# A change to a kernel

A Trainium2 kernel in Tile. Each change is traced through the code before it is run; then its result is given, and at the end why.

## The inputs

From the reference program:

~~~python
D_MODEL = 1024
BATCH = 1
SEQ = 512
DEPTH = 2
DEC_BATCH = 1
DEC_SEQ = 32
PAST_LEN = 128
CHUNK = 64
N_MEM = 256
BRANCH = 2 * D_MODEL
MIX_W = 3 * D_MODEL // 2
MEM_W = D_MODEL // 2
MEM_HEADS = 4
MEM_HD = MEM_W // MEM_HEADS
RW_HD = 64
RW_HEADS = MIX_W // RW_HD
LORA = 64
RW_PROJ = 3 * MIX_W + 2 * LORA
RW_IN = RW_PROJ + MEM_W + BRANCH
DF_HD = 64
DF_HEADS = MIX_W // (2 * DF_HD)
DF_VD = 2 * DF_HD
DF_IN = 3 * MIX_W + MEM_W + BRANCH
Q_BLOCK = 128
N_RWKV = (DEPTH + 1) // 2
N_DIFF = DEPTH // 2
EPS = 1e-6
GN_EPS = 64e-5
NEG_INF = -1e30
kernel_name = 'hybrid_rwkv7_diffattn_stream_step'
~~~

The reference program's inputs, by name, type and shape:

~~~text
x_prompt: float32 [1, 512, 1024]
mem_prompt: float32 [1, 256, 1024]
x_sample: float32 [1, 32, 1024]
state_rwkv: float32 [1, 1, 24, 64, 64]
state_shift: float32 [1, 1, 4736]
cache_k: float32 [1, 1, 128, 12, 128]
cache_v: float32 [1, 1, 128, 12, 128]
cache_mem_k: float32 [2, 1, 256, 4, 128]
cache_mem_v: float32 [2, 1, 256, 4, 128]
norm_w: float32 [2, 1024]
mem_norm_w: float32 [2, 1024]
w_mem_k: float32 [2, 1024, 512]
w_mem_v: float32 [2, 1024, 512]
w_out: float32 [2, 2048, 1024]
final_norm_w: float32 [1024]
rw_in: float32 [1, 1024, 7296]
rw_mu: float32 [1, 4736]
rw_w0: float32 [1, 1536]
rw_w_up: float32 [1, 64, 1536]
rw_a0: float32 [1, 1536]
rw_a_up: float32 [1, 64, 1536]
rw_k_k: float32 [1, 1536]
rw_k_a: float32 [1, 1536]
rw_r_k: float32 [1, 24, 64]
rw_ln_w: float32 [1, 1536]
rw_ln_b: float32 [1, 1536]
df_in: float32 [1, 1024, 7168]
df_lq1: float32 [1, 64]
df_lk1: float32 [1, 64]
df_lq2: float32 [1, 64]
df_lk2: float32 [1, 64]
df_subln: float32 [1, 128]
~~~

## The kernel

This version passes the check below. Parts that the changes do not touch are left out, as marked.

~~~python
import math
from contextlib import ExitStack
from itertools import chain, islice
import concourse.bass as bass
import concourse.tile as tile
from concourse import mybir
from concourse.masks import make_identity
F32 = mybir.dt.float32
F32R = mybir.dt.float32r
BF16 = mybir.dt.bfloat16
I32 = mybir.dt.int32
AF = mybir.ActivationFunctionType
ALU = mybir.AluOpType
AX = mybir.AxisListType
P = 128
# ... lines 16 to 18 left out
TS = 32
# ... lines 20 to 24 left out
NMEM = 256
# ... lines 26 to 87 left out
ZW = 9 * P
class Queue:
    def __init__(self, trunk, engine):
        self.trunk, self.engine, self.last = trunk, engine, None
# ... lines 92 to 94 left out
class Trunk:
# ... lines 96 to 128 left out
    def columns(self, par, name, pool=None, tag="m"):
        src, n = par
        out = self.c.tile([P, n], F32, name=name)
        ps = (pool or self.psm).tile([P, 512], F32, tag=tag, name="ps_par")
# ... lines 133 to 159 left out
    def consts_rwkv(self, c):
        nc, a = self.nc, self.a
        mk = c.tile([P, 2, P], BF16, name="mk")
        self.mk = mk
        nc.gpsimd.memset(mk[:], 1.0)
        for par in range(2):
            for half in range(2):
                strict = (half == 1) if par == 0 else (half == 0)
                for rb in (0, 64):
                    v = mk[rb : rb + 64, par, half * 64 : half * 64 + 64]
# ... lines 170 to 199 left out
        for at, w in ((64, 1.0), (96, -2.0), (98, 1.0), (100, 1.0)):
# ... lines 201 to 213 left out
        for t in self.zr[:2] + [self.bk]:
# ... lines 215 to 232 left out
    def weights(self, src, c0):
# ... lines 234 to 236 left out
        for fn, _ in todo:
            fn()
        return w
    def used(self):
        if self.early:
            w, todo = self.split(self.early.pop(0))
            for fn, _ in todo:
# ... lines 244 to 247 left out
    def split(self, raw):
# ... lines 249 to 251 left out
        for q in range(2):
            k = slice(q * KT // 2, (q + 1) * KT // 2)
# ... lines 254 to 260 left out
    def until(self, fn):
        while any(f is fn for f, _ in self.later):
# ... lines 263 to 274 left out
    def gemm(self, blocks, xs, evac, cols=T, parts=2):
# ... lines 276 to 278 left out
        for s in range(parts):
            ps = self.psg.tile([P, 512], F32, tag="g", name="ps_g")
            out = ps[:, :h]
            v = slice(s * h, s * h + h)
# ... lines 283 to 291 left out
    def steps(self, w, evac):
        for v in (slice(0, TH), slice(TH, T)):
            if len(self.open) > 1:
                self.until(self.open.pop(0))
            ps = self.psg.tile([P, 512], F32, tag="g", name="ps_g")
# ... lines 297 to 306 left out
    def inputs(self):
# ... lines 308 to 310 left out
        with ExitStack() as ctx:
# ... lines 312 to 317 left out
            wm += [self.zr[i // 2][:, i % 2 * 512 : i % 2 * 512 + 512] for i in range(4)]
            def memory(c):
                for i in range(2):
                    f = slice(c * D // 2, c * D // 2 + D // 2)
# ... lines 322 to 361 left out
            pk = [self.psg.tile([P, 512], F32, tag="g", name="ps_g") for _ in range(3)]
            pk.append(self.psx.tile([P, 512], F32, tag="x", name="ps_x"))
# ... lines 364 to 367 left out
            def turn(k):
                ps = ps_mt[k] = self.psm.tile([P, 512], F32, tag="m", name="ps_mt")
# ... lines 370 to 428 left out
            roots(slice(0, 5))
# ... lines 430 to 434 left out
            ps = self.psm.tile([P, 512], F32, tag="m", name="ps_rb")
# ... lines 436 to 442 left out
            roots(slice(5, 7))
# ... lines 444 to 450 left out
            ps = self.psm.tile([P, 512], F32, tag="m", name="ps_ts")
# ... lines 452 to 468 left out
            self.first36 = [self.psg.tile([P, 512], F32, tag="g", name="ps_g") for _ in range(2)]
            for k in range(KT):
                if k < KT - 1:
                    normed(k + 1)
                for t, x in ((hi, self.hh), (hi, self.hl), (lo, self.hh)):
                    for ps, v in zip(self.first36, (slice(0, TH), slice(TH, T))):
# ... lines 475 to 478 left out
                if k > 2 and k < 7:
                    self.mem_out(0, 0, k - 3, tk[k - 3], out, self.psm, "m")
# ... lines 481 to 488 left out
    def memory(self, m):
        mh, ml = self.mem_tiles()
        for k in range(0, KT, 2):
            f = slice(k, k + 2)
# ... lines 493 to 495 left out
    def shifted(self, j, tag, bufs, w=None):
# ... lines 497 to 516 left out
        if w is None:
            if j == NPROJ - 1:
                for ps, v in zip(self.first36, (slice(0, TH), slice(TH, T))):
# ... lines 520 to 528 left out
    def lora_in(self):
# ... lines 530 to 533 left out
        for q, t in enumerate(self.lora):
            h, l = slice(64 * q, 64 * q + 64), slice(64 - 64 * q, 128 - 64 * q)
# ... lines 536 to 539 left out
    def load_up(self, pr):
        self.up = up = self.rp.tile([P, 2, P], F32, tag="r4", name="up", bufs=1)
        for q, n in enumerate(("rw_w_up", "rw_a_up")):
            for rows in (slice(0, 64), slice(64, P)):
# ... lines 544 to 548 left out
    def rw_prep(self, st, rkv):
# ... lines 550 to 560 left out
        for q in range(2):
            h = slice(64 * q, 64 * q + 64)
            self.ve.tensor_tensor(uz[h, q, :], up[h, q, :], uh[h, q, :].bitcast(F32), ALU.subtract)
        yield
        pss = self.psm.tile([P, 512], F32, tag="m", name="ps_ss")
# ... lines 566 to 572 left out
        pss = self.psm.tile([P, 4, 32], F32, tag="m", name="ps_s4")
# ... lines 574 to 577 left out
        def turned(q, s, dst, bias):
            h = slice(s * TH, s * TH + TH)
            ps = self.psm.tile([P, 512], F32, tag="m", name="ps_wa")
# ... lines 581 to 588 left out
        ch = lambda t: t[:, : 8 * 65].rearrange("p (c w) -> p c w", w=65)
        cum = p.tile([P, CW], F32, tag="cum", name="cum", bufs=1)
        self.ve.memset(cum[:].rearrange("p (c w) -> p c w", w=65)[:, :, 0:1], 0.0)
        self.ae.activation(ch(cum[:])[:, :, 1:], th[:, :TP].rearrange("p (c w) -> p c w", w=64), AF.Copy, bias=1.0)
        self.ae.activation(cum[:, 521:CU], th[:, TP:], AF.Copy, bias=1.0)
        yield
        turned(1, 0, ta, self.ha0)
        yield
        turned(1, 1, ta, self.ha0)
        if pr + 1 < NPAIR:
            self.load_up(pr + 1)
        yield
        self.ve.tensor_tensor_scan(cum[:, :CU], self.smask[:, :CU], cum[:, :CU], 0.0, ALU.mult, ALU.add)
        yield
        rr = self.rr
        if pr > 2:
            self.split_roots()
        yield
        de = p.tile([P, CW], F32, tag="de", name="de", bufs=1)
        di = cum
        self.ae.activation(de[:, :CU], cum[:, :CU], AF.Exp, scale=-KAPPA)
        self.ae.activation(di[:, :CU], cum[:, :CU], AF.Exp, scale=KAPPA)
        yield
        pst = self.psx.tile([P, 512], F32, tag="x", name="ps_rt")
        self.te.transpose(pst[:, :P], rr[:].bitcast(F32), self.ident[:])
        r4 = p.tile([P, P], F32R, tag="uh", name="r4", bufs=1)
        self.ae.copy(r4[:], pst[:, :P])
        yield
        st["dl"] = dl = self.rb.tile([P, 9], F32, tag="dl", name="dl", bufs=4)
        self.ve.tensor_copy(dl[:, :8], ch(de[:])[:, :, 64])
        self.ve.tensor_copy(dl[:, 8:9], de[:, CU - 1 : CU])
        st["zr"] = zr = self.zr[pr % 3]
        bk = self.bk
        ch4 = lambda t: t[:, : 8 * 65].rearrange("p (i a w) -> p i a w", a=2, w=65)
        tok = lambda t: t[:, :TP].rearrange("p (i a w) -> p i a w", a=2, w=64)
        quad = lambda t: t[:, :1024].rearrange("p (i q w) -> p i q w", q=4, w=64)
        def decayed(dst, z, x, d, o):
            q = quad(dst[:])
            ov = q[:, :, 1:3, :] if z else q[:, :, 0:4:3, :]
            self.ve.tensor_tensor(ov, tok(x[:]), ch4(d[:])[:, :, :, o : o + 64], ALU.mult)
            so = 1024 + 64 if z else 1024
            self.ve.tensor_tensor(dst[:, so : so + 32], x[:, TP:], d[:, 520 + o : 552 + o], ALU.mult)
        yield
        r = rkv["r"]()
        decayed(zr, 0, r, de, 1)
        yield
        nk = p.tile([P, T], F32, tag="nk", name="nk", bufs=1)
        for q, c0, n in ((0, 0, TP), (1, TP, TS)):
            psb = (self.psx if q else self.psm).tile([P, 512], F32, tag="x" if q else "m", name="ps_b")
            for i in range(4) if q == 0 else (4,):
                m = P if i < 4 else TS
                self.te.matmul(psb[:, i % 4 * P : i % 4 * P + m], self.hs4[:, i, :], r4[:, P - m :], start=True, stop=True)
            self.ve.scalar_tensor_tensor(nk[:, c0 : c0 + n], k[:, c0 : c0 + n], col(self.nkk), psb[:, :n],
                                         ALU.mult, ALU.mult)
        yield
        kf = p.tile([P, T], F32, tag="tmp", name="kf", bufs=2)
        self.ae.activation(kf[:], ta[:], AF.Identity, bias=col(self.omka), scale=col(self.ka2))
        yield
        na = p.tile([P, T], F32, tag="tmp", name="na", bufs=2)
        self.ae.activation(na[:], ta[:], AF.Copy, bias=-0.5, scale=-0.5)
        decayed(zr, 1, nk, de, 0)
        yield
        k2 = k
        spare = nc.gpsimd if pr > 2 else self.ve
        self.ve.tensor_tensor(k2[:], k[:], kf[:], ALU.mult)
        yield
        ba = p.tile([P, T], F32, tag="ta", name="ba", bufs=1)
        self.ve.tensor_tensor(ba[:], nk[:], na[:], ALU.mult)
        yield
        decayed(bk, 1, ba, di, 1)
        yield
        decayed(bk, 0, k2, di, 1)
        st["at"] = at = self.at[pr % 3]
        mk = self.mk[:].rearrange("p a (f c) -> p (a f) c", f=2)
        for q in range(2):
            yield
            ps = [self.psm.tile([P, 4, 2, 64], F32, tag="m", name="ps_at") for _ in range(2)]
            for j in range(4):
                c, i, a = 4 * q + j, j // 2, j % 2
                for h in range(2):
# ... lines 669 to 674 stand in the diff
                    mk.unsqueeze(2).to_broadcast([P, 4, 2, 64]), ALU.mult)
            if q == 0:
                yield
                rkk = p.tile([P, T], F32, tag="tmp", name="rkk", bufs=2)
# ... lines 679 to 692 stand in the diff
                o = (64 if e == 0 else 0) + 32 * b
                n = (e * 2 + b) * 8
                self.se.dma_start(sc1[n : n + 8].rearrange("b s t -> s b t"),
                                  at[o : o + 32, e, 1 - e].rearrange("p i h t -> p (i h) t")[:, :, 32 * b : 32 * b + 32])
        self.se.dma_start(sc1[32:34].rearrange("h s t -> s h t"), ats[64:96, 1, :, :32])
        st["sc1"] = sc1
        st["bv"] = bv = self.bv[pr % 4]
        for s in range(2):
            yield
            v = rkv["v"]()
            h = slice(s * TH, s * TH + TH)
            psq = self.psm.tile([P, 512], F32, tag="m", name="ps_q")
            self.te.matmul(psq[:, :TH], hb[:], rkk[:, h], start=True, stop=True)
            self.ve.tensor_tensor(bv[:, h], psq[:, :TH], v[:, h], ALU.mult)
        st["bt"], st["sv"] = bt, sv = [None] * 3, [None, None, self.svs[pr % 3]]
        yield
        self.ae.activation(bv[:], bv[:], AF.Identity, bias=col(self.lnb))
        ps = self.psm.tile([P, 512], F32, tag="m", name="ps_bts")
        self.te.transpose(ps[:, :P], bk[:, 1024:ZW], self.ident[:])
        self.te.transpose(ps[:, P : 2 * P], v[:, T - P :], self.ident[:])
        bt[2] = self.rb.tile([P, 1, P], F32, tag="bts", name="bts", bufs=2)
        self.ae.copy(bt[2][:, 0, :], ps[:, :P])
        self.ae.copy(sv[2][:TS, 0, :], ps[P - TS :, P : 2 * P])
        for q in range(2):
            yield
            if q:
                ps = self.psm.tile([P, 512], F32, tag="m", name="ps_v")
                for i in range(4):
                    self.te.transpose(ps[:, i * P : i * P + P], v[:, i * P : i * P + P], self.ident[:])
                pv = ps[:].rearrange("p (j c) -> p j c", j=4)
                for u in range(2):
                    if u:
                        yield
                    sv[u] = self.rb.tile([P, 4, P], F32, tag="sv", name="sv", bufs=4)
                    self.ae.copy(sv[u][:64, 0:4:2, :], pv[:64, 2 * u : 2 * u + 2])
                    self.ae.copy(sv[u][64:, 1:4:2, :], pv[64:, 2 * u : 2 * u + 2])
                yield
            ps = self.psm.tile([P, 512], F32, tag="m", name="ps_bt")
            for j in range(4):
                c = 4 * q + j
                self.te.transpose(ps[:, j * P : j * P + P], bk[:, c * P : c * P + P], self.ident[:])
            bt[q] = self.rb.tile([P, 4, P], F32, tag="bt", name="bt", bufs=4)
            self.ae.copy(bt[q][:], ps[:].rearrange("p (j c) -> p j c", j=4))
    def rw_invert(self, st):
        nc, p, sc1 = self.nc, self.rb, st["sc1"]
        if st["pr"] == 1:
            m3 = self.sg2[: NCL * NBLK, :1024].rearrange("p (s t) -> p s t", t=32)
            u3 = self.rk0.tile([P, 10, 64], F32, tag="gsq", name="u3r", bufs=1)
            u3 = u3[: NCL * NBLK].rearrange("p a b -> p (a b)")[:, : self.nr * 32].rearrange("p (n t) -> p n t", t=32)
        else:
            m3 = p.tile([NCL * NBLK, 32, 32], F32, tag="m3", name="m3", bufs=1)[:]
            u3 = p.tile([NCL * NBLK, self.nr, 32], F32, tag="u3", name="u3", bufs=1)[:]
        st["u3"] = u3
        for q in range(NCL):
            self.se.dma_start(m3[q * 32 : q * 32 + 32], sc1[:32])
            self.se.dma_start(m3[96 + 2 * q : 98 + 2 * q], sc1[32:])
        nc.gpsimd.tensor_copy(u3, self.ui[:])
        tm = p.tile([NCL * NBLK, self.nr, 32], F32, tag="tm", name="tm", bufs=1)
        for kx in range(31):
            n = kx // NCL + 1
            wd = 31 - kx
            sh = [NCL * NBLK, n, wd]
            nc.gpsimd.tensor_tensor(tm[:, :n, :wd], u3[:, :n, kx : kx + 1].to_broadcast(sh),
                                    m3[:, kx : kx + 1, kx + 1 :].to_broadcast(sh), ALU.mult)
            nc.gpsimd.tensor_tensor(u3[:, :n, kx + 1 :], u3[:, :n, kx + 1 :], tm[:, :n, :wd], ALU.add)
    def rw_back(self, st):
        u3 = st["u3"]
        st["sc2"] = [self.dp.tile([m, 32, 32], F32, tag=f"sc2{m}", name=f"sc2{m}", bufs=2) for m in (32, 2)]
        for o, t in zip((0, 96), st["sc2"]):
            m = t.shape[0]
            for q in range(NCL):
                n = len(range(q, 32, NCL))
                self.se.dma_start(t[:, q : 32 : NCL, :], u3[o + q * m : o + q * m + m, :n, :])
    def rw_at(self, st):
        at, ats, sc2 = st["at"], st["ats"], st["sc2"]
        for e in range(2):
            o = 64 if e == 0 else 0
            for b in range(2):
                n = (e * 2 + b) * 8
                u = slice(o + 32 * b, o + 32 * b + 32)
                self.se.dma_start(at[u, e, 1 - e].rearrange("p i h t -> p (i h) t")[:, :, 32 * b : 32 * b + 32],
                                  sc2[0][n : n + 8].rearrange("b s t -> s b t"))
        self.se.dma_start(ats[64:96, 1, :, :32], sc2[1].rearrange("h s t -> s h t"))
    def rw_merge(self, st):
        at, p = st["at"], self.rb2
        ab = [at[:, e, 1 - e].rearrange("p i h t -> p (i h) t") for e in range(2)]
        B = [slice(0, 32), slice(32, 64)]
        rows = [(slice(64, 96), slice(96, 128)), (slice(0, 32), slice(32, 64))]
# ... lines 781 to 785 left out
        ps = self.psx.tile([P, 512], F32, tag="x", name="ps_w1")
# ... lines 787 to 793 left out
        ps = self.psx.tile([P, 512], F32, tag="x", name="ps_w2")
# ... lines 795 to 799 left out
    H = [slice(0, 64), slice(64, P)]
    def place(self, st, c):
        at, ats, sv, bt = (st[n] for n in ("at", "ats", "sv", "bt"))
        e = c % 2
        zs, ro = (self.H[1], self.H[0]) if e == 0 else (self.H[0], self.H[1])
        A = [at[:, e, f, c // 2] if c < 8 else ats[:, f] for f in (1 - e, e)]
        return e, zs, ro, A, sv[c // 4][:, c % 4, :], bt[c // 4][:, c % 4, :]
    def rw_values(self, st):
        avz, H = self.avz, self.H
        for sets in (((0, 8),), ((1, 3, 5, 7), (2, 4, 6))):
            yield
            ps = [self.psm.tile([P, 4, P], F32, tag="m", name=f"ps_v{cs[0]}") for cs in sets]
            for j in range(len(sets[0])):
                for h in range(2):
                    for q, cs in zip(ps, sets):
                        if j < len(cs):
                            _, zs, ro, A, cv, _ = self.place(st, cs[j])
                            self.te.matmul(q[zs, j, H[h]], A[0][ro, h, :], cv[ro, H[h]], start=True, stop=True)
            for q, cs in zip(ps, sets):
                e, zs = self.place(st, cs[0])[:2]
                i = slice(0, 5, 4) if cs[0] == 0 else slice(cs[0] // 2, 4)
                self.ae.copy(avz[zs, e, i, :], q[zs, : len(cs)])
    def outputs(self, st, cs, ps, i):
        for h in range(2):
            for c in cs:
                _, _, ro, A, cv, _ = self.place(st, c)
                self.te.matmul(ps[ro, i, self.H[h]], A[1][:, h, :], cv[:, self.H[h]], start=True, stop=True)
    def chunk(self, st, c, S, Snew):
# ... lines 828 to 831 left out
        ps = self.psc.tile([P, 4, P], F32, tag="c", name="ps_c")
        rhs = self.avz[:, e, i, :]
        sd = None
        if c:
            self.te.matmul(ps[:, 0, :], st["zr"][:, c * P : c * P + P], S[:], start=True, stop=True)
# ... lines 837 to 861 left out
    def rw_sample(self, st):
# ... lines 863 to 867 left out
        ps = self.psm.tile([P, 4, P], F32, tag="m", name="ps_si")
        self.te.transpose(ps[:, 0, :], sl[:], self.ident[:])
        S = p.tile([P, P], F32, tag="ssi", name="ssi", bufs=1)
# ... lines 871 to 874 left out
    def rw_outputs(self, st):
        nc, pr, yt = self.nc, st["pr"], st["yt"]
        yield
        ps = self.psx.tile([P, 4, P], F32, tag="x", name="ps_yc")
# ... lines 879 to 896 left out
    def shift_out(self):
        ps = self.psm.tile([P, 512], F32, tag="m", name="ps_sh")
# ... lines 899 to 903 left out
    def state_out(self, S, dst):
        nc, p = self.nc, self.rk0
        ps = self.psm.tile([P, 4, P], F32, tag="m", name="ps_so")
        self.te.transpose(ps[:, 0, :], S[:], self.ident[:])
        so = p.tile([P, 64], F32, tag="so", name="so", bufs=1)
        for h in range(2):
            hc = slice(64 * h, 64 * h + 64)
# ... lines 911 to 927 left out
    def gate(self, src, c0):
        self.gates += 1
        sg, _, evac = self.gate_evac(self.gates)
# ... lines 931 to 938 left out
    def rw_finish(self, st):
# ... lines 940 to 958 left out
        for q, c0, n in ((0, 0, TP), (1, TP, TS)):
            ps = (self.psm if q else self.psx).tile([P, 512], F32, tag="m" if q else "x", name="ps_y")
# ... lines 961 to 1003 left out
        ps = ps_pool.tile([P, 512], F32, tag=ps_tag, name="ps_mkt")
# ... lines 1005 to 1034 left out
    def mem_block(self, i, kind, h, mh, ml, w, out, ps_pool, ps_tag):
# ... lines 1036 to 1038 left out
        ps = self.psg.tile([P, 512], F32, tag="g", name="ps_g")
# ... lines 1040 to 1049 left out
    def softmax(self, ps, n, p, pt=None):
# ... lines 1051 to 1065 left out
    def mem_steps(self, st, i, h, p, two):
        nc, a = self.nc, self.a
        yield
        mk = p.tile([P, NMEM], F32, tag="mhk", name="mhk", bufs=two)
# ... lines 1070 to 1077 left out
        self.se.dma_start(mk[:], self.mem[i, 0][h][:])
# ... lines 1079 to 1082 left out
        ps = self.psm.tile([P, 512], F32, tag="m", name="ps_ck")
# ... lines 1084 to 1087 left out
        def scores(tiles):
            ps = self.psm.tile([P, 512], F32, tag="m", name="ps_mm")
            for u, t in enumerate(tiles):
                c = min(t * P, T - P)
                self.te.matmul(ps[:, u * NMEM : u * NMEM + NMEM], st["q"][:, c : c + P], (mk if t < 4 else ck)[:],
# ... lines 1093 to 1107 left out
        def turned(tiles, pt, _):
            k = len(tiles)
            ps = self.psm.tile([P, 512], F32, tag="m", name="ps_mt2")
# ... lines 1111 to 1137 left out
        pool, tag = (self.psm, "m") if self.ordered else (self.psg, "g")
# ... lines 1139 to 1165 left out
    def w_out(self, i, p, order, consume, extra=None, o=None):
# ... lines 1167 to 1172 left out
        def ahead(n):
            for _ in range(n):
# ... lines 1175 to 1184 left out
        ws, ps = {}, {}
        halves = [slice(0, TH), slice(TH, T)]
        def products():
            for k, q, gs, last in units:
# ... lines 1189 to 1192 left out
                if q == 0 and k not in ps:
                    pool, tag = (self.psc, "c") if k == 1 else (self.psg, "g")
                    ps[k] = [pool.tile([P, 512], F32, tag=tag, name="ps_g") for _ in range(2)]
# ... lines 1196 to 1224 left out
    def token_rms(self, sums, p, tiles=range(5)):
        nc = self.nc
        ps = self.psx.tile([P, 512], F32, tag="x", name="ps_n")
# ... lines 1228 to 1231 left out
        v = slice(tiles[0], tiles[-1] + 1)
# ... lines 1233 to 1237 left out
    def layer0(self, mem):
# ... lines 1239 to 1244 left out
        with ExitStack() as ctx:
            cpool = self.pool("rwc", 1, ctx=mctx, side="right")
            ca, ma = (ctx.enter_context(ExitStack()) for _ in range(2))
            self.rp = self.pool("rwa", 1, ctx=ca, side="right")
            self.bk = self.rp.tile([P, ZW], F32, name="bk")
# ... lines 1250 to 1259 left out
            rkv = [{} for _ in range(NPAIR)]
# ... lines 1261 to 1297 left out
            def add_mems(i, kind, hl):
                src, out = self.mem_source(i, kind)
                for h in range(MH):
                    def make(wt, h=h):
                        yield from self.mem_block(i, kind, h, *hl(), wt, out, self.psm, "m")
                    add(None, src, h * P, make)
            mems, came, made = [{} for _ in range(MH)], [], {}
# ... lines 1305 to 1335 left out
            def stream():
                raws = [self.load(*b[:2]) for b in blocks[:2]]
                wt = self.split(raws.pop(0))
                for _ in wt[1]:
                    self.put_off(*_)
                for i, (_, _, make) in enumerate(blocks):
# ... lines 1342 to 1346 left out
                    for _ in nxt[1] if nxt else ():
                        self.put_off(*_)
# ... lines 1349 to 1354 left out
            def fill(n, each=6):
                while n > 0:
                    for _ in range(min(n, each)):
# ... lines 1358 to 1377 left out
            self.zr.append(self.rb2.tile([P, ZW], F32, name="zr2"))
# ... lines 1379 to 1382 left out
            self.pads(self.zr[2])
# ... lines 1384 to 1398 left out
            for pr in range(NPAIR):
                mplan = MPLAN.get(pr, ())
                kept = KEPT if pr + 3 == NPAIR else 0
                took = [HOP + sum(us for x in y for kind, d, us, _ in x if 0 <= pr + d < NPAIR) for y in PLAN]
                load = [HOPV[k % 3] + sum(us for x in y for kind, d, _, us in x if 0 <= pr + d < NPAIR) for k, y in enumerate(PLAN)]
# ... lines 1404 to 1445 left out
                if pr + 3 == NPAIR:
                    for _ in range(3):
# ... lines 1448 to 1463 left out
        with ExitStack() as ctx:
            p = self.pool("wo0", 1, ctx=ctx)
            sums = p.tile([P, T], F32, name="sums")
            xs, again = [], self.mem_again(mh, ml)
            def rows(k):
                if k < KT:
                    x = p.tile([P, 5, P], F32, tag="xr", name="xr", bufs=2)
                    f = slice(k * P, k * P + P)
# ... lines 1472 to 1475 left out
            def residual(k, vs):
                if vs[0].start == 0:
                    rows(k + 1)
                for v in vs:
                    ps = self.psm.tile([P, 512], F32, tag="m", name="ps_x")
# ... lines 1481 to 1494 left out
            def both():
                yield from main
                for _ in range(2):
# ... lines 1498 to 1512 left out
            for _ in both:
# ... lines 1514 to 1518 left out
            kv = chain(*(self.mem_kv(1, mh, ml, kind, self.psm, "m") for kind in range(2)))
            next(kv)
            pr = [self.psc.tile([P, 512], F32, tag="c", name="ps_r") for _ in range(2)]
# ... lines 1522 to 1535 left out
            for _ in kv:
# ... lines 1537 to 1551 left out
    def layer1(self):
# ... lines 1553 to 1558 left out
        with ExitStack() as ctx:
            with ExitStack() as c2:
# ... lines 1561 to 1568 left out
                for t in self.kz:
                    for m in range(2):
                        r = slice(64 - 64 * m, P - 64 * m)
# ... lines 1572 to 1583 left out
            sums = p.tile([P, T], F32, name="sums")
            ys = [p.tile([P, D], F32, name=f"fy{i}") for i in range(5)]
            rows = [P] * 4 + [TS]
            def transposed(s, pool, tag, tiles=range(5)):
                for i in tiles:
# ... lines 1589 to 1592 left out
                    yield i, slice(P - rows[i], P), ps
            def consume(k, ps, v):
                x = self.x1[:, k, v]
                if k == KT - 1:
# ... lines 1597 to 1601 left out
                    if not v.start:
                        pn.append(begun((0, 1), self.psx, "x"))
# ... lines 1604 to 1608 left out
                if k == 3 and v.start:
                    for i, n, pf in transposed(0, [self.psm] * 5, "mmmmm"):
# ... lines 1611 to 1623 left out
            def finish(tiles):
# ... lines 1625 to 1628 left out
                v = slice(tiles[0], tiles[-1] + 1)
                self.rsqrt(rs[:, v], ps[:, : len(tiles)], p, f"tm_t{tiles[0]}")
                for i, n, pf in transposed(1, [self.psm, self.psm, self.psc, self.psm, self.psg], "mmcmg", tiles):
# ... lines 1632 to 1635 left out
            for _ in self.w_out(1, p, order, consume, o=made)[0]:
                pass
        self.hctx.close()
    def block(self, w, c0, evac, pieces=()):
# ... lines 1640 to 1645 left out
        for _, fn in pieces:
            fn()
    def groups(self, w, p, mp, nlam, aside, free):
        late = []
        for hg in range(3):
# ... lines 1651 to 1654 left out
            def gate(c0, pieces):
                self.gates += 1
                sg, _, evac = self.gate_evac(self.gates)
                self.block(w, 3 * MIXW + 512 + c0, evac, pieces)
                return sg
            for j, (parts, it) in enumerate(heads):
# ... lines 1661 to 1670 left out
                if j == 3 and hg < 2:
                    mem = [self.mem_turn(1, 2 * hg + i, mp) for i in range(2)]
                    for _ in range(2):
# ... lines 1674 to 1722 left out
    def diff_head(self, gr, j, p, nlam):
        h, o = 4 * gr["hg"] + j, self.o
        st, rows = {}, [slice(0, 64), slice(64, P)]
# ... lines 1726 to 1747 left out
        def turned(x, n):
            t = p.tile([P, 4, P], F32, tag="kt" if n == 4 else "vt", name="kt" if n == 4 else "vt", bufs=n - 3)
            ps = self.psm.tile([P, 512], F32, tag="m", name="ps_kv")
# ... lines 1751 to 1755 left out
        def scores(t):
            n, S = (t + 1) * P, []
            for m in range(2):
                ps = self.psc.tile([P, 512], F32, tag="c", name="ps_s")
                c = slice(t * P, t * P + P)
# ... lines 1761 to 1767 left out
        def probs(t):
            n = (t + 1) * P
            ps = self.psm.tile([P, 512], F32, tag="m", name="ps_aT")
# ... lines 1771 to 1774 left out
        def weighted(t):
            aT, ot = st["aT", t], st["ot"]
            po = self.psx.tile([P, 512], F32, tag="x", name="ps_o")
# ... lines 1778 to 1782 left out
        def steps():
# ... lines 1784 to 1793 left out
            if j == 0:
                ps = self.psm.tile([P, 512], F32, tag="m", name="ps_ckT")
# ... lines 1796 to 1804 left out
            ps = self.psm.tile([P, 512], F32, tag="m", name="ps_sc")
# ... lines 1806 to 1813 left out
            ps = self.psm.tile([P, 512], F32, tag="m", name="ps_kvs")
# ... lines 1815 to 1838 left out
    def diff_end(self, gr, nlam):
        hg, p, ssb, vs, ss, o = gr["hg"], self.dfp, gr["ssb"], gr["vs"], gr["ss"], self.o
        _, srs = self.softmax([ssb[:, m, :] for m in range(2)], P + TS, p, ssb)
# ... lines 1842 to 1846 left out
        ps = self.psm.tile([P, 512], F32, tag="m", name="ps_saT")
# ... lines 1848 to 1853 left out
        po = self.psx.tile([P, 512], F32, tag="x", name="ps_os")
        for j in range(4):
            rj = slice(32 * j, 32 * j + 32)
            self.te.matmul(po[rj, :P], aT[:, rj], gr["cv"][:, j, :], start=True, stop=False,
                             tile_position=(0, 32 * j))
        for j in range(4):
            rj = slice(32 * j, 32 * j + 32)
# ... lines 1861 to 1871 left out
        psT = self.psx.tile([P, 512], F32, tag="x", name="ps_osT")
# ... lines 1873 to 1876 left out
        while True:
# ... lines 1878 to 1881 left out
            ps = self.psm.tile([P, 512], F32, tag="m", name="ps_oT")
# ... lines 1883 to 1893 left out
    def run(self):
        PS = bass.MemoryType.PSUM
        self.dp = self.pool("scr", 1, space=bass.MemoryType.DRAM)
        self.psg = self.pool("psg", 3, space=PS)
        self.psm = self.pool("psm", 2, space=PS)
        self.psx = self.pool("psx", 1, space=PS)
# ... lines 1900 to 1904 left out
        self.te, self.ve, self.ae, self.se = (Queue(self, e) for e in (nc.tensor, nc.vector, nc.scalar, nc.sync))
        self.c = self.pool("const", 1)
        self.hctx = ExitStack()
        hp = self.pool("h", 1, ctx=self.hctx, side="right")
        self.hh = hp.tile([P, KT, T], F32R, name="hh")
        self.hl = hp.tile([P, KT, T], F32R, name="hl")
# ... lines 1911 to 1916 left out
        self.zr = [self.rb.tile([P, ZW], F32, name=f"zr{i}") for i in range(2)]
        self.at = [self.rb.tile([P, 2, 2, 4, 2, 64], F32, name=f"at{i}") for i in range(2)]
# ... lines 1919 to 1941 left out
def kernel(**inputs):
# ... lines 1943 to 1947 left out
    for name in _INS:
        v = _np.ascontiguousarray(inputs[name])
        arrays[f"in_{name}_dram"] = v
        args.append(nc.dram_tensor(f"in_{name}_dram", v.shape, mybir.dt.from_np(v.dtype), kind="ExternalInput").ap())
    for i, shape in enumerate(_OUTS):
        args.append(nc.dram_tensor(f"out_{i}_dram", shape, F32, kind="ExternalOutput").ap())
# ... lines 1954 to 1957 left out
~~~

## The check

Each version is built for the chip and then run in the instruction-level simulator with its race detector on. The run must end, and the outputs must be finite and agree with the reference within bounds. A version can fail by a data race, a semaphore race, a deadlock, NaN or inf, wrong values, a read of memory that it has not written, or a refusal by the build. The simulator fills memory that was never written with NaN and refuses most reads of bytes that still belong to an earlier tile. Tile gives a tile its slot at its first write; tiles of one tag take their slots in the order in which the code first writes them, while other ready work may be reordered; a deadlock over slots is found when the kernel is built.

## Change 1, to the kernel above

~~~diff
--- before.py
+++ after.py
@@ -669,6 +669,11 @@
                     hp = slice(64 * h, 64 * h + 64)
                     self.te.matmul(ps[h][:, 2 * a : 2 * a + 2, i, :], bk[hp, c * P : c * P + P],
                                    zr[hp, c * P : c * P + P], start=True, stop=True)
+            if q:
+                pa = self.psx.tile([P, 512], F32, tag="x", name="ps_ats")
+                for h in range(2):
+                    hp = slice(64 * h, 64 * h + 64)
+                    self.te.matmul(pa[:, h * P : h * P + P], bk[hp, 1024:ZW], zr[hp, 1024:ZW], start=True, stop=True)
             for h in range(2):
                 self.ve.tensor_tensor(
                     at[:].rearrange("p a f i h c -> p (a f) i h c")[:, :, 2 * q : 2 * q + 2, h, :], ps[h][:],
@@ -679,14 +684,10 @@
                 spare.tensor_tensor(rkk[:], r[:], k2[:], ALU.mult)
                 hb = p.tile([P, P], F32, tag="hb", name="hb", bufs=1)
                 self.ae.activation(hb[:], self.hblk[:], AF.Copy, scale=col(self.rk))
-        yield
         st["ats"] = ats = self.rb.tile([P, 2, 2, 64], F32, tag="ats", name="ats", bufs=3)
-        ps = [self.psm.tile([P, 512], F32, tag="m", name="ps_ats") for _ in range(2)]
         for h in range(2):
-            hp = slice(64 * h, 64 * h + 64)
-            self.te.matmul(ps[h][:, :P], bk[hp, 1024:ZW], zr[hp, 1024:ZW], start=True, stop=True)
-        for h in range(2):
-            self.ve.tensor_tensor(ats[:, :, h, :], ps[h][:, :P].rearrange("p (f c) -> p f c", f=2), mk[:, :2], ALU.mult)
+            self.ve.tensor_tensor(ats[:, :, h, :], pa[:, h * P : h * P + P].rearrange("p (f c) -> p f c", f=2), mk[:, :2], ALU.mult)
+        yield
         sc1 = self.dp.tile([NBLK, 32, 32], F32, tag="sc1", name="sc1", bufs=2)
         for e in range(2):
             for b in range(2):
~~~

### Trace

1. The diff, hunk by hunk.
- Hunk 1: inside `for q in range(2)`, at q = 1, adds a PSUM tile `pa` of shape [128, 512] fp32 from pool `psx`, tag "x", and two matmuls into `pa[:, h * P : h * P + P]` from `bk[hp, 1024:ZW]` and `zr[hp, 1024:ZW]`.
- Hunk 2: removes the two `psm` tiles "ps_ats" and their matmuls, makes the `ats` multiplies read `pa`, and moves the `yield` from before `st["ats"] = ...` to after those multiplies.

2. Is `pa` defined at its read? The loop runs q = 0, then q = 1; `if q:` binds `pa` on the last trip, and the read comes after the loop. The name is bound in every call of `rw_prep`.

3. Shapes. `ZW = 9 * P` = 1152, so `1024:ZW` is 128 columns. For h = 0 the operands are partitions 0 to 63, [64, 128] each; for h = 1 partitions 64 to 127. Each output is [128, 128] fp32: h = 0 takes columns 0 to 127 (bytes 0 to 511), h = 1 columns 128 to 255 (bytes 512 to 1023). Both fit in the 2048 bytes of the tile. The reader takes `pa[:, h * P : h * P + P]`, exactly the columns written.

4. Are the SBUF operands written before the moved matmuls? `decayed(zr, 0, r, de, 1)` and `decayed(zr, 1, nk, de, 0)` write `zr` columns 1024 to 1055 and 1088 to 1119; `decayed(bk, 1, ...)` and `decayed(bk, 0, ...)` do the same for `bk`. All four stand above `for q in range(2)`. The lines that fill the other columns are left out; the move crosses only the q = 1 `at` multiplies and one `yield`, and none of the printed lines there writes `bk` or `zr`.

5. Can the single slot of `psx` deadlock? `self.pool("psx", 1, space=PS)` has one slot. `pa` is first written in the q = 1 trip. `if q == 0:` skips the inner `yield` on that trip, and hunk 2 moves the next `yield` below the `ats` multiplies. No other generator can therefore trace an "x" tile between the write and the last read of `pa`. Whether another generator holds an "x" tile across its own `yield` (`ps_yc`, `ps_w1`, `ps_y`) is in lines left out. The `ats` tile, `bufs=3`, gets its first write one `yield` earlier and keeps its order within the tag.

6. Written-bits. Both matmuls carry `start=True, stop=True`. The second clears the bits of the bank on all four quadrants, but leaves the data of columns 0 to 127, and nothing accumulates there afterwards. The values read by `ats` would be right if both writes land.

7. Neighbours on TensorE. The two new matmuls are adjacent, with no instruction traced between them. The first reads operands that start at partition 0, the second at partition 64, each with K = 64. The Trainium skill, "TensorE: Matmul & The Clock Gate", states that the row of the tile position follows the partition where the operands start, and that matmuls in distinct row groups run concurrently, starting a few nanoseconds apart. So h = 0 is row tile 0 and h = 1 is row tile 64, and they overlap in time.

8. Which banks do they write? Before the change, `ps = [self.psm.tile(...) for _ in range(2)]` gave each h its own tile, and two live tiles occupy two banks. The `ps_at` matmuls keep that form: `ps[h]` for `hp`. After the change both write `pa`, a single 2 KiB tile, hence one bank, and both cover all 128 partitions, so all four quadrants are shared.

9. Is that permitted? The Trainium skill, "PSUM — Partial Sum Buffer", states that different row tiles may not access one bank at the same time, that software has to synchronise them, and that two such writes into one bank and quadrant raised the collision error from four fp32 columns per matmul upward. Here each writes 128 columns. Disjoint columns do not help, since collision goes by bank and quadrant.

10. Does anything order the pair? The byte ranges are disjoint, so there is no write-after-write on data. Tile gives two TensorE instructions queue order only. Matmuls start and end in program order, but step 7 shows their writes overlap between those points. The second matmul's inputs come from the same `decayed` instructions as the first's, so it has no further wait to separate it. The body of `Queue`, through which `self.te.matmul` passes, is left out.

11. Remaining places. The removed block took with it only the slot waits of two "m" tiles; `psq` then follows `ps_at` in that tag. The VectorE multiplies read one PSUM input plus `mk` in SBUF, which is legal, and wait on the bank's writes. PSUM use does not grow.

12. Weighing. The unsynchronised row-tile pair in the one bank of `pa` is present in every call of `rw_prep`, first at pr = 0, on every schedule. A slot deadlock on "x" is not shown by the printed lines and ranks below it. The forecast is a PSUM bank conflict between the h = 0 and h = 1 matmuls, reported as a data race.

Verdict before the run: it fails with a data race (chance of passing: 10 in 100).

### Result

The version failed with a data race.

~~~text
PsumBankConflict: PSUM bank conflict (core 0): PE WRITE(ps_ats_1118) and the earlier PE WRITE(ps_ats_1118) both use PSUM bank 5, partitions 0-31, and nothing orders them: the earlier instruction is PE instruction #464 and engine PE is only synchronized with PE instructions through #439. PSUM collision: two Tensor Engine matmuls from different row tiles (stationary operands at SBUF partitions 0 and 64, tiling mode 64x128) write the same PSUM bank quadrant (partitions 0-127 and 0-127) without ordering. The PE array runs different row tiles of one tiling mode concurrently; on trn2 this is NRT error 1004 (PSUM_COLLISION) at 4 or more fp32 columns per matmul and silently wrong sums at 1-2 columns.
Prior Instruction I-1119 :  PE Matmult out=[dt.float32@ps_ats_1118_set:[[512, 128], [1, 128]]] in=[dt.float32@zr0_87_set+1024:[[1152, 64], [1, 128]], dt.float32@bk_483_set+1024:[[1152, 64], [1, 128]]] start_tensor_calc=True stop_tensor_calc=True tile_size=(64, 128) tile_position=(0, 0) 
Current Instruction I-1120 :  PE Matmult out=[dt.float32@ps_ats_1118_set+128:[[512, 128], [1, 128]]] in=[dt.float32@zr0_87_set+74752:[[1152, 64], [1, 128]], dt.float32@bk_483_set+74752:[[1152, 64], [1, 128]]] start_tensor_calc=True stop_tensor_calc=True tile_size=(64, 128) tile_position=(64, 0)  update:S[PE_49]+=2
~~~

## Trying a fix

Steps 7 to 10 of the trace found this fault. I-1119 at tile_position (0, 0) and I-1120 at (64, 0) are the h = 0 and h = 1 matmuls into `pa`, both in PSUM bank 5; PE is synchronized only through #439, and the earlier write is #464.

~~~diff
--- before.py
+++ after.py
@@ -672,7 +672,5 @@
             if q:
                 pa = self.psx.tile([P, 512], F32, tag="x", name="ps_ats")
-                for h in range(2):
-                    hp = slice(64 * h, 64 * h + 64)
-                    self.te.matmul(pa[:, h * P : h * P + P], bk[hp, 1024:ZW], zr[hp, 1024:ZW], start=True, stop=True)
+                self.te.matmul(pa[:, :P], bk[:64, 1024:ZW], zr[:64, 1024:ZW], start=True, stop=True)
             for h in range(2):
                 self.ve.tensor_tensor(
@@ -687,5 +685,8 @@
         st["ats"] = ats = self.rb.tile([P, 2, 2, 64], F32, tag="ats", name="ats", bufs=3)
         for h in range(2):
-            self.ve.tensor_tensor(ats[:, :, h, :], pa[:, h * P : h * P + P].rearrange("p (f c) -> p f c", f=2), mk[:, :2], ALU.mult)
+            if h:
+                pa = self.psx.tile([P, 512], F32, tag="x", name="ps_ats")
+                self.te.matmul(pa[:, :P], bk[64:, 1024:ZW], zr[64:, 1024:ZW], start=True, stop=True)
+            self.ve.tensor_tensor(ats[:, :, h, :], pa[:, :P].rearrange("p (f c) -> p f c", f=2), mk[:, :2], ALU.mult)
         yield
         sc1 = self.dp.tile([NBLK, 32, 32], F32, tag="sc1", name="sc1", bufs=2)
~~~

The h = 1 matmul now writes a second "x" tile. `psx` has one slot, so that write must wait for the h = 0 multiply, which itself waited for the h = 0 matmul; the row tiles can no longer overlap in the bank. The order matmul, multiply, matmul, multiply has no cycle and no `yield` inside, and PSUM use stays the same. The remaining risk is an "x" tile held elsewhere in left-out lines, or a second fault hidden by the first. A pass is likely. Chance of passing: 88 in 100.

The patched version passed the check.

The run confirms that the row-tile conflict is gone and that a second "x" tile brings no deadlock; the patched version was not run on a chip. The patch cures the fault with more order than needed: the h = 1 matmul waits for the h = 0 `ats` multiply, where a second bank would need no order. It gives up the overlap of the pair and moves the h = 1 matmul out of the q = 1 trip.

## Why change 1 failed

The rule is in the Trainium skill, "PSUM — Partial Sum Buffer": different row tiles may not write one bank at once, and software must order them. Disjoint columns give no protection. In the original kernel, `ps[h]` gave each row tile its own tile. A chip would be harmed too, since each of these matmuls is far wider than the four fp32 columns from which that page reports error 1004 (not run on a chip).

The trace in hindsight. Steps 7 to 10 decided it, and they hold. Step 10 left the body of `Queue` open; the message settles that nothing there orders the pair. Step 5 left a slot deadlock on "x" open; the failing version was built and run as far as the conflict, and the patched version takes the "x" slot twice and passed. Step 4 rested on left-out lines for the remaining columns of `bk` and `zr`; the patched version reads the same ranges, for h = 1 after the loop, and passed.

To carry over. When a change merges the outputs of several matmuls into one PSUM tile, compare the start partitions of their operands. If they are different row tiles of one tiling mode, as with 0 and 64, and write the same bank quadrant, each needs its own PSUM tile, or a wait or an explicit drain between them, even where the columns are disjoint.
